# A change to a kernel

A Trainium2 kernel in raw Bass. Each change is traced through the code before it is run; then its result is given, and at the end why.

## The inputs

From the reference program:

~~~python
D_MODEL = 1024
BATCH = 1
SEQ = 512
DEPTH = 1
CHUNK = 64
LEFT_CHUNKS = 8
BAND = (LEFT_CHUNKS + 1) * CHUNK
N_HEADS = 8
HEAD_DIM = 64
D_ATTN = N_HEADS * HEAD_DIM
REL_CLIP = 128
D_CONV = 512
CONV_WIDTH = 31
N_BRANCH = 2
D_IN = 3 * D_ATTN + 2 * D_CONV + N_BRANCH * D_MODEL
D_FF = 2816
EPS = 1e-6
DEPTH_2 = 2
Q_BLOCK = 128
N_MIXERS = 2
N_RET_LAYERS = (DEPTH_2 + 1) // 2
N_DIFF_LAYERS = DEPTH_2 // 2
MIX_WIDTH = D_MODEL
MEM_LEN = 256
MEM_HEADS = 4
MEM_HEAD_DIM = 64
MEM_WIDTH = MEM_HEADS * MEM_HEAD_DIM
MAIN_WIDTH = MIX_WIDTH - MEM_WIDTH
RET_HEADS = 6
RET_V_DIM = MAIN_WIDTH // RET_HEADS
RET_QK_DIM = RET_V_DIM // 2
DIFF_HEADS = 6
DIFF_HEAD_DIM = MAIN_WIDTH // (2 * DIFF_HEADS)
DIFF_V_DIM = 2 * DIFF_HEAD_DIM
IN_WIDTH = 3 * MAIN_WIDTH + MEM_WIDTH
FFN_DIM = -(-8 * D_MODEL // (3 * 256)) * 256
_drawn_inputs = setup_inputs
def setup_inputs(seed=0):
    out = dict(first_inputs(seed))
    for name, value in second_inputs(seed + 1).items():
        if name != "x":
            out[name + "_2"] = value
    return out
def setup_inputs(seed=0):
    import zlib
    import numpy as np
    out = dict(_drawn_inputs(seed))
    spreads = {}
    factors = {'ffn2_norm_post': 2.824,
     'attn_norm_w_2': 3.184,
     'mem_norm_w_2': 8.0,
     'mem_q_norm_w_2': 8.0,
     'mem_k_norm_w_2': 8.0,
     'ret_gn_w_2': 8.0,
     'diff_q_norm_w_2': 8.0,
     'diff_k_norm_w_2': 8.0,
     'diff_lambda_q2_2': 8.0,
     'diff_lambda_k2_2': 8.0,
     'diff_subln_w_2': 181.729,
     'ffn_norm_w_2': 4.082,
     'diff_lambda_q1_2': 3.849}
    for name, (base, spread) in spreads.items():
        noise = np.random.default_rng([zlib.crc32(name.encode()), seed]).standard_normal(out[name].shape)
        drawn = base * np.exp(spread * noise) if base else spread * noise
        out[name] = __import__('jax').numpy.asarray(drawn.astype(out[name].dtype))
    for name, factor in factors.items():
        out[name] = (out[name] * factor).astype(out[name].dtype)
    return out
~~~

## The kernel

This version passes the check below. Parts that the changes do not touch are left out, as marked.

~~~python
from contextlib import ExitStack
import math
import numpy as np
import concourse.bass as bass
from concourse import mybir
F32 = mybir.dt.float32
F32R = mybir.dt.float32r
ALU = mybir.AluOpType
ACT = mybir.ActivationFunctionType
AX_X = mybir.AxisListType.X
P = 128
S = 512
D = 1024
ND = D // P
# ... lines 15 to 18 left out
MEM = 256
NMT = MEM // P
NEG = -1e30
HEADS, HD = 8, 64
CH = 512 // P
TAPS = 31
PAD = TAPS - 1
RET_H, DIFF_H, MEM_H = 6, 6, 4
# ... lines 27 to 33 left out
AHEAD = 3
LAG = 4
GU = 2 * NF
F1_GU = 0
# ... lines 38 to 41 left out
MX_OUT = MX_AO + 4
F2_GU = MX_OUT + ND
# ... lines 44 to 60 left out
NCOLS = _columns()
SEL64_AT = 2 * P
NCONST = 2 * P + 2
def shape_constants():
# ... lines 65 to 70 left out
    spread = np.zeros((12, 6, P), np.float32)
# ... lines 72 to 76 left out
    dist = np.abs(u[None, :] - p[:, None]).astype(np.float32)
    seen = (u[None, :] // 64) >= (p[:, None] // 64)
    decay = np.where(seen[None], np.exp(log_gamma[:, None, None] * dist[None]), 0.0).astype(np.float32)
    decay *= np.float32(0.125)
    slopes = (2.0 ** (-8.0 * np.arange(1, DIFF_H + 1, dtype=np.float32) / DIFF_H)).astype(np.float32)
# ... lines 82 to 88 stand in the diff
        "decay": np.ascontiguousarray(decay.transpose(1, 0, 2)),
        "alibi": np.ascontiguousarray(alibi.transpose(1, 0, 2)),
# ... lines 91 to 99 left out
    plan = [[] for _ in range(N_IN1)]
# ... lines 101 to 112 left out
def beside_layer0():
    plan = [[] for _ in range(N_IN2)]
    plan[3] = [("mv", 0), ("mv", 1), ("sq", "mk0", 0), ("sq", "mk0", 1), ("stat", "mk0", 0), ("stat", "mk0", 1), ("root", "mk0")]
    plan[4] = [("rows", "mk0"), ("out", "mk0", 0), ("out", "mk0", 1)]
    plan[5] = [("sq", "qc0", 0), ("sq", "qc0", 1), ("stat", "qc0", 0), ("stat", "qc0", 1), ("root", "qc0")]
# ... lines 118 to 125 left out
    for h, k in enumerate((12, 12, 13, 14, 15, 16)):
        plan[k].append(("stat", "o0", h))
    plan[16].append(("root", "o0"))
# ... lines 129 to 138 stand in the diff
    plan[3] = [("mv", 0), ("mv", 1), ("sq", "mk1", 0), ("sq", "mk1", 1), ("stat", "mk1", 0), ("stat", "mk1", 1), ("root", "mk1")]
    plan[4] = [("rows", "mk1"), ("out", "mk1", 0), ("out", "mk1", 1)]
    plan[5] = [("sq", "k1", 0), ("sq", "k1", 1), ("stat", "k1", 0), ("sq", "k1", 2), ("stat", "k1", 1), ("sq", "k1", 3),
               ("stat", "k1", 2), ("stat", "k1", 3)]
    plan[6] = [("sq", "k1", 4), ("sq", "k1", 5), ("stat", "k1", 4), ("stat", "k1", 5), ("root", "k1")]
    plan[7] = [("rows", "k1")] + [("out", "k1", i) for i in range(6)]
    plan[8] = [("lam",), ("sq", "qc1", 0), ("sq", "qc1", 1), ("stat", "qc1", 0), ("stat", "qc1", 1), ("root", "qc1")]
    for i in range(6):
        plan[9 + i].append(("sq", "q1", i))
    for it in range(MEM_H * TT + LAG):
# ... lines 149 to 162 stand in the diff
         ("block", 0, 1), ("stat", "o1b", 0), ("block", 1, 6), ("diff", 22), ("block", 1, 7), ("block", 1, 0), ("sq", "o1b", 1), ("diff", 23),
         ("block", 1, 1), ("stat", "o1b", 1), ("root", "o1b"), ("block", 2, 6), ("diff", 24), ("rows", "o1b"), ("block", 2, 7),
         ("block", 2, 0), ("out", "o1b", 0), ("diff", 25), ("block", 2, 1), ("out", "o1b", 1), ("sq", "o1c", 0), ("diff", 26),
# ... lines 166 to 178 stand in the diff
    with ExitStack() as ctx:
        ctx.enter_context(nc.sbuf_tensor("fence", [P, 53200], F32))
        FENCE = FENCE_AT
        taken = [FENCE]
        def place(name, shape, dt, at=None):
            size = 4 * int(np.prod(shape[1:]))
            if at is None:
                at = taken[0]
                taken[0] += (size + 31) // 32 * 32
            return nc.alloc_sbuf_tensor_at(name, shape, dt, offset=at)
        def sem(name):
            return ctx.enter_context(nc.semaphore(name))
        H = place("H", [P, ND, S], F32)
# ... lines 192 to 201 left out
        MTOK = place("MTOK", [P, NMT, D], F32, tmp_at)
        COL = place("COL", [P, NCOLS], F32)
# ... lines 204 to 210 stand in the diff
        IDENT, ONES = CONST[:, 0:P], CONST[:, P:2 * P]
        KB = 2048
        AH = place("AH", [P, NF, S], F32R, arena)
        AL = place("AL", [P, NF, S], F32R, arena + NF * KB)
        FG = place("FG", [P, ND, S], F32, arena)
# ... lines 216 to 222 left out
        CPAD = 544
# ... lines 224 to 227 left out
        BIAS1 = place("BIAS1", [P, HEADS, 256], F32, arena + 38 * KB + CH * CPAD * 4)
        V2 = place("V2", [P, TT, MAIN], F32, arena + 20 * KB)
        TAB = place("TAB", [P, 6, S], F32, arena + 26 * KB)
        SB2 = place("SB2", [P, 6, S], F32, arena + 32 * KB)
        PT2 = place("PT2", [P, 2, S], F32, arena + 38 * KB)
        MKT = place("MKT", [P, NMT, MEM], F32, arena + 40 * KB)
        MV = place("MV", [P, NMT, MEM], F32, arena + 41 * KB)
        SPREAD = place("SPREAD", [P, 6, P], F32, arena + 42 * KB)
# ... lines 236 to 242 stand in the diff
        YH = place("YH", [P, 6, S], F32R, arena)
        YL0 = place("YL0", [P, 6, S], F32R, arena + 20 * KB)
        YL1 = place("YL1", [P, 6, S], F32R, arena + 6 * KB)
        YHM = place("YHM", [P, 2, S], F32R, arena + 18 * KB)
# ... lines 247 to 253 stand in the diff
        hi_ready, lo_ready, unit_done = sem("hi_ready"), sem("lo_ready"), sem("unit_done")
        tile_ready = sem("tile_ready")
        xT_done = sem("xT_done")
        h_new, xh_ready, x_ready = sem("h_new"), sem("xh_ready"), sem("x_ready")
# ... lines 258 to 263 left out
        froot_done, f_scaled = sem("froot_done"), sem("f_scaled")
# ... lines 265 to 275 left out
        qk_done, sb_done, nmax_done = sem("qk_done"), sem("sb_done"), sem("nmax_done")
        exp_done, rinv_done, p_done = sem("exp_done"), sem("rinv_done"), sem("p_done")
# ... lines 278 to 281 left out
        memh_done, meml_done, mem_ev = sem("memh_done"), sem("meml_done"), sem("mem_ev")
        mv_turned, mv_ready = sem("mv_turned"), sem("mv_ready")
        gn_sq, gn_stat, gn_root = sem("gn_sq"), sem("gn_stat"), sem("gn_root")
        gn_rec, gn_spread, gn_out = sem("gn_rec"), sem("gn_spread"), sem("gn_out")
        gn_rows, gn_row_out, gains_set = sem("gn_rows"), sem("gn_row_out"), sem("gains_set")
# ... lines 287 to 291 left out
        def col(name, i=0, rows=slice(None)):
            at, n = COLS[name]
            return COL[rows, at + i:at + i + 1]
        def view(ap):
            return ap.bitcast(F32)
# ... lines 297 to 337 left out
        def att_group_rows(A, s):
            h, i = A.steps[s]
            return slice(0, P) if A.name == "diff" else slice(64 * (h % 2), 64 * (h % 2) + 64)
        def stat_cols(A, s, c):
            k = (s % 4) * A.maps + c
# ... lines 343 to 352 stand in the diff
                ("mk0", 2, 64, MEM), ("qc0", 2, 64, S), ("o0", 6, 128, S), ("mk1", 2, 64, MEM), ("k1", 6, 64, S),
# ... lines 354 to 360 stand in the diff
                    "mk0": lambda: MKT[:, i, :], "mk1": lambda: MKT[:, i, :],
                    "o0": lambda: O2R[:, i, :], "o1a": lambda: O2[:, i, :], "o1b": lambda: O2[:, 2 + i, :],
# ... lines 363 to 372 stand in the diff
                eng.wait_ge(mem_ev, 4 * int(name[2]) + i + 1)
            elif name[0] in "qk":
# ... lines 375 to 379 left out
            else:
                eng.wait_ge(oh_done, atts["diff"].g0 + {"a": 0, "b": 2, "c": 4}[name[2]] + i + 1)
# ... lines 382 to 387 left out
        SUMS_ON_DVE = (1, 2, 3)
        LO_POOL = [MX_IN + k for k in range(22, 36)] + [LAYER0 + LAYER_UNITS + 4 + k for k in range(14, 24)]
# ... lines 390 to 396 stand in the diff
        def _(sp):
            def x_quarter(i):
                part = slice(2 * P * i, 2 * P * (i + 1))
# ... lines 400 to 407 stand in the diff
                slot = RAW[:, j, :]
                if len(src.shape) == 3:
                    slot = slot.rearrange("p (t n) -> p t n", n=src.shape[2])
                sp.dma_start(slot, src).then_inc(raw_in[j], 16)
            def tile_src(w, n):
                return w.rearrange("(t p) n -> p t n", p=P)[:, :, bass.ts(n, P)]
            def tiles(w, n0, count, u0):
# ... lines 415 to 423 left out
                for k in range(count // 4 * 4, count):
                    load(u0 + k, (u0 + k) % RING, tile_src(w, n0 + k))
# ... lines 426 to 433 stand in the diff
                if u0 == 0:
                    body(0, True)
                    lo = 1
# ... lines 437 to 439 left out
                rows = wd.rearrange("(t p) n -> t p n", p=P)
# ... lines 441 to 495 left out
            def lo(u):
                pool.wait_ge(hi_ready, u + 1)
                pool.wait_ge(lo_ready, u)
                nc.gpsimd.tensor_tensor(WLO[:, u % RING, :], RAW[:, u % RING, :], view(WHI[:, u % RING, :]), ALU.subtract).then_inc(lo_ready, 1)
# ... lines 500 to 528 left out
        def _(act):
            def hi(u, j=None):
                if isinstance(u, int):
                    if u >= UNITS:
                        return
                    j = u % RING
                    act.wait_ge(raw_in[j], 16 * (u // RING + 1))
                    if u >= RING:
                        act.wait_ge(unit_done, u - RING + 1)
                nc.scalar.activation(WHI[:, j, :], RAW[:, j, :], ACT.Copy).then_inc(hi_ready, 1)
# ... lines 539 to 564 left out
            def ffn_act(f, s, u0, after_gu=None, in_down=None):
                T0 = NF * f
                def body(i):
                    first = isinstance(i, int)
# ... lines 569 to 602 left out
            def post_root(p):
                four = 1 if p == 1 else 4
                act.wait_ge(fstat_done, ND * (p + 1))
                nc.scalar.activation(RT[:, :], bank[7 if p == 1 else 0][:, 0:TT], ACT.Sqrt, scale=four / D,
                                     bias=EPSC[:, four // 4:four // 4 + 1]).then_inc(froot_done, 1)
            def down_wait(e, t8):
                def wait(eng, n):
                    if n < ND - 1:
                        eng.wait_ge(tile_ready, (ND - 1) * t8 + n + 1)
                    else:
                        eng.wait_ge(unit_done, e)
                return wait
            def attention_act(A, it):
                n = len(A.steps)
                if it < n:
                    w = att_width(A, it)
                    for c in range(A.maps):
                        nmax, total, _ = stat_cols(A, it, c)
                        act.wait_ge(nmax_done, A.m0 + it * A.maps + c + 1)
                        src = att_sb(A, it, c)[:, 0:w]
                        if A.name.startswith("mem"):
                            if it >= 4:
                                act.wait_ge(p_turned, A.s0 + it - 3)
# ... lines 626 to 632 stand in the diff
                    act.wait_ge(p_turned, A.s0 + s + 1)
# ... lines 634 to 642 left out
            def stage(phase, what):
# ... lines 644 to 654 left out
                elif kind == "sq":
                    name, i = what[1:]
                    n, size, width, t0, k, q0 = gns[name]
# ... lines 658 to 661 left out
                elif kind == "root":
# ... lines 663 to 669 stand in the diff
                    n, size, width, t0, k, q0 = gns[what[1]]
                    act.wait_ge(gn_rows, ROWED.index(what[1]) + 1)
# ... lines 672 to 674 left out
                elif kind == "out" and what[1][:2] == "o1":
                    h = {"a": 0, "b": 2, "c": 4}[what[1][2]] + what[2]
                    act.wait_ge(gn_out, gns[what[1]][5] + what[2] + 1)
# ... lines 678 to 705 left out
                elif kind == "ln_root":
                    act.wait_ge(ln_var, CH)
                    nc.scalar.activation(ACC[:, :], bank[7][:, :], ACT.Sqrt, scale=1.0 / 512, bias=EPSC[:, 0:1]).then_inc(ln_root, 1)
                elif kind == "ln_silu":
                    t = what[1]
                    act.wait_ge(ln_norm, t + 1)
                    nc.scalar.activation(CO[:, t, :], CO[:, t, :], ACT.Silu, scale=col("ln_g", t), bias=col("ln_b", t)).then_inc(ln_silu, 1)
                elif kind == "ln_hi":
# ... lines 714 to 725 stand in the diff
                post_square(0, n, wait)
# ... lines 727 to 771 left out
            def mem_sums(layer):
                act.wait_ge(mem_in, 16 * (layer + 1))
                for t in range(NMT):
                    if t:
                        act.wait_ge(mem_ss, NMT * layer + t)
                    nc.scalar.activation(SQ[:, :, :].rearrange("p a n -> p (a n)"), MTOK[:, t, :], ACT.Square,
                                         accum_out=LAM[:, 6 + t:7 + t]).then_inc(mem_ss, 1)
                act.wait_ge(mem_ss, NMT * (layer + 1))
                nc.scalar.activation(LAM[:, 6:8], LAM[:, 6:8], ACT.Sqrt, scale=1.0 / D, bias=EPSC[:, 0:1]).then_inc(mem_root, 1)
            ffn_act(1, 2, F2_GU, lambda: mem_load(0), lambda: mem_sums(0))
            for layer in range(2):
# ... lines 783 to 788 left out
                    post_root(2)
# ... lines 790 to 796 stand in the diff
                    if layer:
# ... lines 798 to 831 left out
        def _(dve):
            def lo(u, j=None):
                if isinstance(u, int):
                    if u >= UNITS:
                        return
                    if u in LO_POOL:
                        return
                    j = u % RING
                    dve.wait_ge(hi_ready, u + 1)
                    if u - 1 in LO_POOL:
                        dve.wait_ge(lo_ready, u)
                nc.vector.tensor_tensor(WLO[:, j, :], RAW[:, j, :], view(WHI[:, j, :]), ALU.subtract).then_inc(lo_ready, 1)
# ... lines 844 to 849 left out
            def site_dve(s, n):
                dve.wait_ge(xh_ready, ND * s + n + 1)
                nc.vector.scalar_tensor_tensor(out=XL[:, n, :], in0=H[:, n, :], scalar=col(SITES[s], n), in1=view(XH[:, n, :]),
                                               op0=ALU.mult, op1=ALU.subtract).then_inc(x_ready, 1)
# ... lines 854 to 868 left out
            def ffn_dve(f, s, u0, in_down=None):
# ... lines 870 to 873 left out
                def body(i):
                    first = isinstance(i, int)
# ... lines 876 to 911 left out
            def post_gain(p, n, name):
                dve.wait_ge(fsq_done, ND * p + n + 1)
                nc.vector.tensor_scalar(FG[:, n, :], bank[MIX_BANK[n] if p == 1 else n][:, :], col(name, n), None, ALU.mult).then_inc(fg_done, 1)
            def post_update(p, s, early=()):
                dve.wait_ge(fg_done, ND * (p + 1))
# ... lines 917 to 934 stand in the diff
                def ready(n):
                    if n < ND - 1:
                        dve.wait_ge(tile_ready, (ND - 1) * t8 + n + 1)
                    else:
                        dve.wait_ge(unit_done, e)
                return ready
            def attention_dve(A, it):
                n = len(A.steps)
# ... lines 943 to 949 stand in the diff
                        dve.wait_ge(bias_masked, 1)
                    if A.name == "diff":
                        dve.wait_ge(tab_in, 32)
                if it < n:
                    h, i = A.steps[it]
                    w = att_width(A, it)
                    for c in range(A.maps):
                        m = A.m0 + it * A.maps + c
                        nmax, total, rinv = stat_cols(A, it, c)
                        src = bank[2 + (it * A.maps + c) % 2][:, 0:w]
                        scale = att_scale(A, it, c)
                        dve.wait_ge(qk_done, m + 1)
                        if is_mem:
                            if it >= 4:
                                dve.wait_ge(exp_done, m - 3)
                            nc.vector.tensor_reduce(nmax, src, AX_X, ALU.max, negate=True).then_inc(sb_done, 1)
                            dve.wait_ge(sb_done, m + 1)
                            nc.vector.tensor_scalar(nmax, nmax, scale, None, ALU.mult).then_inc(nmax_done, 1)
                            continue
                        sb = att_sb(A, it, c)
                        if it >= 4:
# ... lines 971 to 986 stand in the diff
                if 0 <= s < n:
                    w = att_width(A, s)
                    m = A.m0 + s * A.maps
                    for c in range(A.maps):
                        _, total, rinv = stat_cols(A, s, c)
                        dve.wait_ge(exp_done, m + c + 1)
                        nc.vector.reciprocal(rinv, total).then_inc(rinv_done, 1)
# ... lines 994 to 996 left out
                    if A.maps == 1:
                        nc.vector.tensor_scalar(p0, p0, r0, None, ALU.mult).then_inc(p_done, 1)
# ... lines 999 to 1006 left out
                if s >= 0 and s % A.per_group == A.per_group - 1 and A.name != "diff":
                    g = s // A.per_group
                    high, low = (OH1[:, g, :], OL1[:, g, :]) if A.name == "b1" else (YHM[:, g, :], YLM[:, g, :])
# ... lines 1010 to 1014 left out
            def stage(phase, what):
# ... lines 1016 to 1049 left out
                elif kind == "ret" and what[1] < RET_H * TT:
# ... lines 1051 to 1059 left out
                    nc.vector.tensor_tensor(SB2[:, k % 3, 0:w], bank[2 + k % 2][:, 0:w], TAB[:, h, 0:w], ALU.mult).then_inc(ret_decayed, 1)
                elif kind == "ln_sum" and what[1] == CH - 1:
                    dve.wait_ge(ln_sum, 1)
                    for t in range(CH):
                        nc.vector.scalar_tensor_tensor(out=CO[:, t, :], in0=bank[7][:, :], scalar=-1.0 / 512, in1=CO[:, t, :],
                                                       op0=ALU.mult, op1=ALU.add).then_inc(ln_cent, 1)
# ... lines 1066 to 1068 left out
                elif kind == "ln_norm":
                    dve.wait_ge(ln_rstd, 1)
                    for t in range(CH):
                        nc.vector.tensor_tensor(CO[:, t, :], CO[:, t, :], ACC[:, :], ALU.mult).then_inc(ln_norm, 1)
                elif kind == "ln_hi":
# ... lines 1074 to 1094 stand in the diff
            inverse("p0", froot_done, 1)
            lo(MX_IN + AHEAD)
            post_update(0, 1)
            def evacuate(phase, s, u_in, k, order):
# ... lines 1099 to 1103 left out
                for j in (range(last + 1) if k == last else [k]):
                    dve.wait_ge(unit_done, u_in + j + 1)
                    nc.vector.tensor_tensor(U[:, order[j], :], bank[unit_bank(j)][:, :], R[:, :], ALU.mult).then_inc(ev, 1)
# ... lines 1107 to 1169 left out
            def mem_scale(layer):
# ... lines 1171 to 1173 left out
                for t in range(NMT):
                    nc.vector.tensor_scalar(MTOK[:, t, :], MTOK[:, t, :], LAM[:, 6 + t:7 + t], None, ALU.mult).then_inc(mem_norm, 1)
            ffn_dve(1, 2, F2_GU, lambda: mem_scale(0))
            for layer in range(2):
# ... lines 1178 to 1183 left out
                else:
                    ready = down_ready(u0, 2)
                    for n in range(ND):
                        ready(n)
                        nc.vector.tensor_tensor(H[:, n, :], H[:, n, :], bank[n][:, :], ALU.add).then_inc(h_new, 1)
# ... lines 1189 to 1195 stand in the diff
                else:
                    for n in range(ND):
# ... lines 1198 to 1202 left out
                for m in range(4):
                    dve.wait_ge(unit_done, u0 + m + 1)
                    dst = MKT[:, m, :] if m < NMT else MVT[:, m - NMT, :]
                    nc.vector.tensor_copy(dst, bank[MEM_BANK[m]][:, 0:MEM]).then_inc(mem_ev, 1)
# ... lines 1207 to 1232 left out
        def _(pe):
# ... lines 1234 to 1249 left out
            def pair(u, banks, xh, xl, before):
                for k in range(ND):
                    before(k)
                    for m in range(2):
# ... lines 1254 to 1256 left out
                        if k == ND - 1:
                            mm.then_inc(unit_done, 1)
# ... lines 1259 to 1262 left out
                mm.then_inc(stat_done, 1)
            def spread(norm, b):
# ... lines 1265 to 1281 stand in the diff
                with pe.Fori(1, NF // 2) as i:
                    body(i)
                v0 = u0 + GU
                def down(k, j, order, start, stop, tiles):
                    pe.wait_ge(lo_ready, v0 + k + 1)
                    for n in order:
# ... lines 1288 to 1294 stand in the diff
                for n in (4, 5, 6, 7, 0, 1, 2, 3):
                    if n == 0:
                        pe.wait_ge(g_scaled, T0 + NF)
                        pe.wait_ge(u_scaled, T0 + NF)
                    mm = split_product(v0 % RING, P * n, AH[:, 0, :], AL[:, 0, :], bank[n][:, :], True, False)
                mm.then_inc(unit_done, 1)
                down(1, (v0 + 1) % RING, range(ND), False, False, False)
                with pe.Fori(0, (NF - 6) // 4) as i:
                    for k in range(2, 6):
                        pe.wait_ge(lo_ready, i * 4 + (v0 + k + 1))
                        for n in range(ND):
                            mm = split_product((v0 + k) % RING, P * n, AH[:, i * 4 + k, :], AL[:, i * 4 + k, :], bank[n][:, :], False, False)
                        mm.then_inc(unit_done, 1)
                pe.wait_ge(al_ready, T0 + NF)
                for k in range(NF - 4, NF):
                    down(k, (v0 + k) % RING, range(ND), False, k == NF - 1, k == NF - 1)
            def post_stat(p, n):
                b = 7 if p == 1 else 0
                pe.wait_ge(fsq_done, ND * p + n + 1)
                if n == 0 and p != 1:
                    pe.wait_ge(fg_done, ND * p + 1)
                for t in range(TT):
# ... lines 1317 to 1323 stand in the diff
                if it == 0 and A.name != "b1":
                    name = "k1" if A.name == "diff" else "mk" + A.name[3]
                    pe.wait_ge(gn_out, gns[name][5] + gns[name][0])
# ... lines 1327 to 1332 stand in the diff
                        m = A.m0 + it * A.maps + c
                        k = it * A.maps + c
                        if k >= 2:
                            pe.wait_ge(exp_done if A.name.startswith("mem") else sb_done, m - 1)
                        elif m >= 2:
                            pe.wait_ge(exp_done, A.m0)
# ... lines 1339 to 1364 left out
            def stage(phase, what):
# ... lines 1366 to 1383 left out
                elif kind == "stat":
                    name, i = what[1:]
                    n, size, width, t0, k, q0 = gns[name]
# ... lines 1387 to 1418 left out
                elif kind == "ret":
                    it = what[1]
                    if it < RET_H * TT:
                        h, j = it // TT, it % TT
                        w = S - P * j
                        rows = slice(64 * (h % 2), 64 * (h % 2) + 64)
# ... lines 1425 to 1458 left out
                elif kind == "block":
# ... lines 1460 to 1462 left out
                    if k == 6:
# ... lines 1464 to 1466 left out
                        if n >= 2 and layer:
                            pe.wait_ge(sb_done, atts["diff"].m0 + 2 * DIFF_H * TT)
# ... lines 1469 to 1472 left out
                    elif k < 6:
                        pe.wait_ge(mx_ready, ND + 6 * layer + k + 1)
# ... lines 1475 to 1490 stand in the diff
                    b = unit_bank(k)
# ... lines 1492 to 1529 left out
            for n in range(2, ND):
# ... lines 1531 to 1533 left out
                if n == 2:
# ... lines 1535 to 1557 stand in the diff
                    tile_unit(u, u % RING, bank[MEM_BANK[m]][:, 0:MEM], MH, ML)
# ... lines 1559 to 1562 left out
                if layer:
                    pe.wait_ge(oh_done, atts["diff"].g0 + DIFF_H)
                    pe.wait_ge(gn_out, gns["o1c"][5] + 1)
                for n in range(4, ND):
# ... lines 1567 to 1569 left out
                    mm.then_inc(unit_done, 1)
# ... lines 1571 to 1577 left out
def pack_columns(inputs):
    def tiles(a):
# ... lines 1580 to 1592 left out
        "mem": tiles(inputs["mem_norm_w_2"]),
# ... lines 1594 to 1596 left out
        "dk": halves(inputs["diff_k_norm_w_2"]), "subln": tiles(inputs["diff_subln_w_2"]),
# ... lines 1598 to 1601 left out
    return np.ascontiguousarray(np.concatenate([parts[name] for name in COLS], 1))
# ... lines 1603 to 1620 left out
~~~

## The check

Each version is built for the chip and then run in the instruction-level simulator with its race detector on. The run must end, and the outputs must be finite and agree with the reference within bounds. A version can fail by a data race, a semaphore race, a deadlock, NaN or inf, wrong values, a read of memory that it has not written, or a refusal by the build. The simulator fills memory that was never written with NaN and refuses most reads of bytes that still belong to an earlier tile.

## Change 1, to the kernel above

~~~diff
--- before.py
+++ after.py
@@ -82,7 +82,7 @@
     rel = u - 384
     dist = np.abs(p[:, None] - rel[None, :]).astype(np.float32)
     seen = np.floor_divide(rel[None, :], 64) <= (p[:, None] // 64)
-    alibi = np.where(seen[None], -slopes[:, None, None] * dist[None], np.float32(NEG)).astype(np.float32)
+    alibi = np.float32(8.0) * np.where(seen[None], -slopes[:, None, None] * dist[None], np.float32(NEG)).astype(np.float32)
     return {
         "const": const,
         "spread": spread.reshape(12, 6 * P),
@@ -129,10 +129,10 @@
     plan[17].append(("rows", "o0"))
     for h in range(RET_H):
         plan[17].append(("out", "o0", h))
-        if h < 4:
-            plan[18].append(("silu", h))
-            plan[19].append(("gated", h))
-    plan[19].append(("silu", 4))
+    for h in range(3):
+        plan[17].append(("silu", h))
+    plan[18] = [("silu", 3)] + [("gated", h) for h in range(4)]
+    plan[19] = [("silu", 4), ("gated", 4)]
     return plan
 def beside_layer1():
     plan = [[] for _ in range(N_IN2)]
@@ -149,14 +149,16 @@
         plan[9 + it // 4].append(("mem1", it))
     for i in range(6):
         plan[9 + i].append(("stat", "q1", i))
-    plan[14].append(("root", "q1"))
+    plan[14] = [("sq", "q1", 5), ("stat", "q1", 5), ("root", "q1"), ("rows", "q1"), ("out", "q1", 0), ("out", "q1", 1)]
     for h in range(5):
         steps = [("diff", TT * h + i) for i in range(TT)]
         plan[15 + h] = steps[:2] + [("turn", h)] + steps[2:]
+        if h < 4:
+            plan[15 + h].insert(1, ("out", "q1", 2 + h))
     plan[19] = [("sq", "o1a", 0), ("sq", "o1a", 1), ("diff", 16), ("stat", "o1a", 0), ("stat", "o1a", 1), ("diff", 17),
                 ("root", "o1a"), ("turn", 4), ("diff", 18), ("rows", "o1a"), ("out", "o1a", 0), ("diff", 19), ("out", "o1a", 1)]
     return plan
-TAIL0 = [("block", 0, k) for k in (6, 7)] + [("silu", 5), ("gated", 4)] + [("block", 0, k) for k in (0, 1, 2, 3)] + \
+TAIL0 = [("silu", 5)] + [("block", 0, k) for k in (6, 7, 0, 1, 2, 3)] + \
         [("gated", 5), ("low", 5), ("block", 1, 6), ("block", 1, 7), ("block", 0, 4), ("block", 1, 0), ("block", 1, 1), ("block", 0, 5)] + \
         [("block", 1, k) for k in (2, 3, 4, 5)] + [("block", n, k) for n in (2, 3) for k in (6, 7, 0, 1, 2, 3, 4, 5)]
 TAIL1 = [("block", 0, 6), ("block", 0, 7), ("diff", 20), ("turn", 5), ("low", 1), ("sq", "o1b", 0), ("block", 0, 0), ("diff", 21),
@@ -166,13 +168,15 @@
          ("low", 3), ("block", 3, 6), ("block", 3, 7), ("diff", 27), ("block", 3, 0), ("sq", "o1c", 1), ("stat", "o1c", 0), ("block", 3, 1),
          ("block", 0, 2), ("block", 1, 2), ("stat", "o1c", 1), ("root", "o1c"),
          ("block", 2, 2), ("block", 3, 2), ("block", 0, 3), ("rows", "o1c"), ("block", 1, 3), ("out", "o1c", 0),
-         ("block", 2, 3), ("out", "o1c", 1), ("low", 5), ("block", 3, 3), ("block", 0, 4), ("block", 1, 4), ("block", 2, 4), ("block", 3, 4),
-         ("block", 0, 5), ("block", 1, 5), ("block", 2, 5), ("block", 3, 5)]
+         ("block", 2, 3), ("out", "o1c", 1), ("low", 5), ("block", 3, 3), ("block", 0, 4), ("block", 1, 4), ("block", 0, 5),
+         ("block", 2, 4), ("block", 1, 5), ("block", 3, 4), ("block", 2, 5), ("block", 3, 5)]
 def unit_bank(k):
     return (1, 2, 3, 0)[k] if k < 4 else 1 - k % 2
 def out_bank(n):
     return (1, 0)[n] if n < 2 else n
 MEM_BANK = (3, 4, 5, 6)
+def turn_bank(layer, k):
+    return 4 + k % 4 if layer == 0 else k % 4
 MIX_BANK = (4, 5, 6, 0, 1, 2, 3, 4)
 SPREAD_SLOT = [3, 2, 2]
 def build(nc, d, out):
@@ -204,7 +208,7 @@
         CONST = place("CONST", [P, NCONST], F32)
         EPSC = place("EPSC", [P, 3], F32)
         RT = place("RT", [P, TT], F32)
-        PG = place("PG", [P, 3], F32)
+        PG = place("PG", [P, 2], F32)
         STAT = place("STAT", [P, 32], F32)
         LAM = place("LAM", [P, 8], F32)
         arena = taken[0]
@@ -236,7 +240,6 @@
         YLM = place("YLM", [P, 2, S], F32R, arena + 42 * KB + 3072)
         GR = place("GR", [P, 48], F32, arena + 44 * KB + 3072)
         RQC = place("RQC", [P, 16], F32, arena + 44 * KB + 3072 + 192)
-        RQD = place("RQD", [P, 48], F32, arena + 44 * KB + 3072 + 256)
         MVT = place("MVT", [P, NMT, MEM], F32, arena + 38 * KB)
         MH = place("MH", [P, ND, MEM], F32R, arena + 20 * KB)
         ML = place("ML", [P, ND, MEM], F32R, arena + 24 * KB)
@@ -247,7 +250,7 @@
         O2 = place("O2", [P, 6, S], F32, arena + 12 * KB)
         O2R = place("O2R", [P, 6, S], F32, arena + 6 * KB)
         bank = [ctx.enter_context(nc.psum_tensor(f"bank{i}", [P, S], F32)) for i in range(8)]
-        const_in = sem("const_in")
+        const_in, col_in = sem("const_in"), sem("col_in")
         eps_set = sem("eps_set")
         x_in = [sem(f"x_in{i}") for i in range(4)]
         raw_in = [sem(f"raw_in{i}") for i in range(RING)]
@@ -343,10 +346,8 @@
             return STAT[:, k:k + 1], STAT[:, 8 + k:9 + k], STAT[:, 16 + k:17 + k]
         def att_scale(A, s, c):
             h, i = A.steps[s]
-            if A.name == "b1":
+            if A.name in ("b1", "diff"):
                 return 0.125
-            if A.name == "diff":
-                return RQD[:, 12 * i + 2 * h + c:12 * i + 2 * h + c + 1]
             return RQC[:, 4 * i + h:4 * i + h + 1]
         gns, t0, q0 = {}, 0, 0
         for k, (name, n, size, width) in enumerate((
@@ -354,7 +355,7 @@
                 ("qc1", 2, 64, S), ("q1", 6, 64, S), ("o1a", 2, 128, S), ("o1b", 2, 128, S), ("o1c", 2, 128, S))):
             gns[name] = (n, size, width, t0, k, q0)
             t0 += n
-            if name not in ("qc0", "qc1", "q1"):
+            if name not in ("qc0", "qc1"):
                 q0 += n
         def gn_tile(name, i):
             return {"qc0": lambda: U[:, 18 + i, :], "qc1": lambda: U[:, 18 + i, :],
@@ -363,10 +364,10 @@
                     "o1c": lambda: O2[:, 4 + i, :], "q1": lambda: U[:, i, :], "k1": lambda: U[:, 6 + i, :]}[name]()
         def gn_gain(name, i):
             return {"mk0": lambda: PG[:, 0:1], "mk1": lambda: PG[:, 1:2], "o0": lambda: col("ret_gn", i),
-                    "k1": lambda: PG[:, 2:3]}.get(name, lambda: LAM[:, 5:6])()
+                    "q1": lambda: col("dq"), "k1": lambda: col("dk")}.get(name, lambda: LAM[:, 5:6])()
         def gn_table(name):
             n, size, width, t0, k, q0 = gns[name]
-            to = RQC if name in ("qc0", "qc1") else RQD if name == "q1" else GR
+            to = RQC if name in ("qc0", "qc1") else GR
             return to[:, 0:2 * n * (width // P)]
         def gn_source(eng, name, i):
             if name[:2] == "mk":
@@ -390,7 +391,7 @@
         E0 = [0, N_IN1, N_IN1 + N_IN2]
         def v_place(phase, a):
             return (V1 if phase == 0 else V2)[:, :, P * a:P * a + P]
-        ROWED = ["mk0", "o0", "mk1", "k1", "o1a", "o1b", "o1c"]
+        ROWED = ["mk0", "o0", "mk1", "k1", "q1", "o1a", "o1b", "o1c"]
         PLAN1, PLAN2, TAIL = beside_mixer(), [beside_layer0(), beside_layer1()], [TAIL0, TAIL1]
         block = ctx.enter_context(nc.Block())
         @block.sync
@@ -400,8 +401,6 @@
                 sp.dma_start(XTOK[:, :, part], d["x"][0].rearrange("(t p) n -> p t n", p=P)[:, :, part]).then_inc(x_in[i], 16)
             sp.dma_start(CONST[:, :], d["const"]).then_inc(const_in, 16)
             x_quarter(0)
-            sp.dma_start(COL[:, :], d["cols"]).then_inc(const_in, 16)
-            x_quarter(1)
             def load(u, j, src):
                 if not isinstance(u, int) or u >= RING:
                     sp.wait_ge(lo_ready, u - RING + 1)
@@ -426,8 +425,10 @@
             def ffn(wg, wu, up0, wd, u0):
                 def body(i, first):
                     for k in range(4):
-                        if u0 == 0 and first and k in (1, 2):
-                            x_quarter(k + 1)
+                        if u0 == 0 and first and k == 2:
+                            sp.dma_start(COL[:, :], d["cols"]).then_inc(col_in, 16)
+                            for q in (1, 2, 3):
+                                x_quarter(q)
                         w, off = (wg, 0) if k % 2 == 0 else (wu, up0)
                         load(u0 + i * 4 + k, (u0 + k) % RING, tile_src(w, off + i * 2 + k // 2))
                 lo = 0
@@ -626,7 +627,8 @@
                             nc.scalar.activation(src, bank[2 + it % 2][:, 0:w], ACT.Exp, scale=att_scale(A, it, c), bias=nmax,
                                                  accum_out=total).then_inc(exp_done, 1)
                         else:
-                            nc.scalar.activation(src, src, ACT.Exp, bias=nmax, accum_out=total).then_inc(exp_done, 1)
+                            nc.scalar.activation(src, src, ACT.Exp, scale=0.125 if A.name == "diff" else 1.0, bias=nmax,
+                                                 accum_out=total).then_inc(exp_done, 1)
                 s = it - 3
                 if 0 <= s < n:
                     w = att_width(A, s)
@@ -663,7 +665,7 @@
                     name = what[1]
                     n, size, width, t0, k, q0 = gns[name]
                     act.wait_ge(gn_stat, t0 + n)
-                    scale, eps = (1.0, 2) if name[0] == "q" else (1.0 / size, 0)
+                    scale, eps = (1.0, 2) if name[:2] == "qc" else (1.0 / size, 0)
                     table = gn_table(name)
                     nc.scalar.activation(table, bank[7][:, 0:table.shape[1]], ACT.Sqrt, scale=scale, bias=EPSC[:, eps:eps + 1]).then_inc(gn_root, 1)
                 elif kind == "rows":
@@ -714,12 +716,14 @@
                     t = what[1]
                     act.wait_ge(ln_silu, t + 1)
                     nc.scalar.activation(CNH[:, t, :], CO[:, t, :], ACT.Copy).then_inc(ln_hi, 1)
-            for u in range(AHEAD):
-                hi(u)
-            act.wait_ge(const_in, 32)
+            hi(0)
+            hi(1)
+            act.wait_ge(col_in, 16)
             act.wait_ge(eps_set, 3)
             for n in range(ND):
                 site_act(0, n)
+                if n == 5:
+                    hi(2)
             ffn_act(0, 0, F1_GU)
             wait = down_wait(MX_IN, 0)
             for n in range(ND):
@@ -790,7 +794,7 @@
                 hi(u0 + AHEAD)
                 for k in range(ND):
                     act.wait_ge(mem_turned, ND * layer + k + 1)
-                    nc.scalar.mul(MH[:, k, :], bank[4 + k % 2][:, 0:MEM], col("mem", k)).then_inc(memh_done, 1)
+                    nc.scalar.mul(MH[:, k, :], bank[turn_bank(layer, k)][:, 0:MEM], col("mem", k)).then_inc(memh_done, 1)
                 s = 3 + 2 * layer
                 for n in range(ND):
                     site_split(s, n)
@@ -917,18 +921,21 @@
                 dve.wait_ge(spread_done, NORMS.index(f"p{p}") + 1)
                 rms = bank[7 if p == 1 else 0]
                 early = list(early)
+                def scale(n):
+                    nc.vector.tensor_tensor(FG[:, n, :], FG[:, n, :], rms[:, :], ALU.mult).then_inc(f_scaled, 1)
+                scale(0)
                 for n in range(0, ND, 2):
-                    for m in (n, n + 1):
-                        nc.vector.tensor_tensor(FG[:, m, :], FG[:, m, :], rms[:, :], ALU.mult).then_inc(f_scaled, 1)
                     dve.wait_ge(f_scaled, ND * p + n + 1)
                     dve.wait_ge(h_new, ND * s + n)
                     nc.vector.tensor_tensor(H[:, n, :], H[:, n, :], FG[:, n, :], ALU.add).then_inc(h_new, 1)
                     if n:
-                        site_dve(s, n - 2)
                         site_dve(s, n - 1)
+                    scale(n + 1)
+                    if n + 2 < ND:
+                        scale(n + 2)
+                    site_dve(s, n)
                     if n >= 4 and early:
                         lo(early.pop(0))
-                site_dve(s, ND - 2)
                 site_dve(s, ND - 1)
                 site_sums(s)
             def down_ready(e, t8):
@@ -943,7 +950,8 @@
                 is_mem = A.name.startswith("mem")
                 if it == 0:
                     if A.name != "b1":
-                        dve.wait_ge(gn_rec, gns["q1" if A.name == "diff" else "qc" + A.name[3]][4] + 1)
+                        if is_mem:
+                            dve.wait_ge(gn_rec, gns["qc" + A.name[3]][4] + 1)
                         dve.wait_ge(p_turned, A.s0)
                     else:
                         dve.wait_ge(v_turned, 4)
@@ -971,16 +979,17 @@
                             dve.wait_ge(p_turned, A.s0 + it - 3)
                         if c and it >= 2:
                             dve.wait_ge(p_done, A.s0 + it - 1)
-                        if A.name == "b1":
-                            near = min(w, 256)
-                            if w > near:
-                                nc.vector.tensor_scalar(sb[:, 0:w - near], src[:, 0:w - near], scale, BIAS1[:, h, 0:1],
-                                                        ALU.mult, ALU.add)
-                            nc.vector.scalar_tensor_tensor(out=sb[:, w - near:w], in0=src[:, w - near:w], scalar=scale,
-                                                           in1=BIAS1[:, h, 256 - near:256], op0=ALU.mult, op1=ALU.add).then_inc(sb_done, 1)
-                        else:
-                            nc.vector.scalar_tensor_tensor(out=sb[:, 0:w], in0=src, scalar=scale, in1=TAB[:, h, S - w:S],
-                                                           op0=ALU.mult, op1=ALU.add).then_inc(sb_done, 1)
+                        if A.name == "diff":
+                            nc.vector.tensor_tensor_reduce(sb[:, 0:w], src, TAB[:, h, S - w:S], 1.0, -3e38, ALU.add, ALU.max, nmax).then_inc(sb_done, 1)
+                            dve.wait_ge(sb_done, m + 1)
+                            nc.vector.tensor_scalar(nmax, nmax, -0.125, None, ALU.mult).then_inc(nmax_done, 1)
+                            continue
+                        near = min(w, 256)
+                        if w > near:
+                            nc.vector.tensor_scalar(sb[:, 0:w - near], src[:, 0:w - near], scale, BIAS1[:, h, 0:1],
+                                                    ALU.mult, ALU.add)
+                        nc.vector.scalar_tensor_tensor(out=sb[:, w - near:w], in0=src[:, w - near:w], scalar=scale,
+                                                       in1=BIAS1[:, h, 256 - near:256], op0=ALU.mult, op1=ALU.add).then_inc(sb_done, 1)
                         dve.wait_ge(sb_done, m + 1)
                         nc.vector.tensor_reduce(nmax, sb[:, 0:w], AX_X, ALU.max, negate=True).then_inc(nmax_done, 1)
                 s = it - 1
@@ -1074,21 +1083,25 @@
                     t = what[1]
                     dve.wait_ge(ln_hi, t + 1)
                     nc.vector.tensor_tensor(CNL[:, t, :], CO[:, t, :], view(CNH[:, t, :]), ALU.subtract).then_inc(ln_lo, 1)
-            for u in range(AHEAD):
-                lo(u)
-            dve.wait_ge(const_in, 32)
+            for n in range(ND):
+                if n == 2:
+                    lo(0)
+                    lo(1)
+                    dve.wait_ge(col_in, 16)
+                dve.wait_ge(xT_done, n + 1)
+                nc.vector.tensor_copy(H[:, n, :], bank[n][:, :]).then_inc(h_new, 1)
+                if n >= 2:
+                    site_dve(0, n - 2)
+                if n == 7:
+                    lo(2)
+            site_dve(0, ND - 2)
+            site_dve(0, ND - 1)
             nc.vector.tensor_tensor(PG[:, 0:1], col("mq0"), col("mk0"), ALU.mult).then_inc(gains_set, 1)
             nc.vector.tensor_tensor(PG[:, 1:2], col("mq1"), col("mk1"), ALU.mult).then_inc(gains_set, 1)
-            nc.vector.tensor_tensor(PG[:, 2:3], col("dq"), col("dk"), ALU.mult).then_inc(gains_set, 1)
-            dve.wait_ge(gains_set, 3)
+            dve.wait_ge(gains_set, 2)
             nc.vector.tensor_tensor(LAM[0:64, 0:1], col("lq1", 0, slice(0, 64)), col("lk1", 0, slice(0, 64)), ALU.mult).then_inc(lam_prod, 1)
             nc.vector.tensor_tensor(LAM[0:64, 1:2], col("lq2", 0, slice(0, 64)), col("lk2", 0, slice(0, 64)), ALU.mult).then_inc(lam_prod, 1)
-            for n in range(ND):
-                dve.wait_ge(xT_done, n + 1)
-                nc.vector.tensor_copy(H[:, n, :], bank[n][:, :]).then_inc(h_new, 1)
-                if n:
-                    site_dve(0, n - 1)
-            site_dve(0, ND - 1)
+            dve.wait_ge(const_in, 16)
             ffn_dve(0, 0, F1_GU)
             for n in range(ND):
                 post_gain(0, n, "f1_post")
@@ -1189,7 +1202,7 @@
                 lo(u0 + AHEAD)
                 for k in range(ND):
                     dve.wait_ge(memh_done, ND * layer + k + 1)
-                    nc.vector.scalar_tensor_tensor(out=ML[:, k, :], in0=bank[4 + k % 2][:, 0:MEM], scalar=col("mem", k), in1=view(MH[:, k, :]),
+                    nc.vector.scalar_tensor_tensor(out=ML[:, k, :], in0=bank[turn_bank(layer, k)][:, 0:MEM], scalar=col("mem", k), in1=view(MH[:, k, :]),
                                                    op0=ALU.mult, op1=ALU.subtract).then_inc(meml_done, 1)
                 if layer == 0:
                     post_update(2, 3, (u0 + 1 + AHEAD, u0 + 2 + AHEAD))
@@ -1265,17 +1278,22 @@
                 k = NORMS.index(norm)
                 pe.wait_ge(diag_done, TT * (k + 1))
                 nc.tensor.matmul(bank[b][:, :], ONES, ACC[:, :], start=True, stop=True).then_inc(spread_done, 1)
-            def ffn_pe(f, s, u0):
+            def ffn_pe(f, s, u0, p=None, turn_x=None):
                 T0 = NF * f
                 def body(i):
                     for k in range(4):
                         pe.wait_ge(g_scaled if k % 2 == 0 else u_scaled, i * 2 + (T0 + k // 2 - 1))
                         tile_unit(i * 4 + (u0 + k), (u0 + k) % RING, bank[k][:, :], XH, XL)
                 def arrived(k):
+                    if turn_x and k in (1, 3):
+                        turn_x(k + 3)
+                        turn_x(k + 4)
                     pe.wait_ge(x_ready, ND * s + k + 1)
                     if k == 0:
                         pe.wait_ge(h_new, ND * s + 2)
                 pair(u0, (0, 1), XH, XL, arrived)
+                if turn_x:
+                    pe.wait_ge(h_new, ND)
                 tile_unit(u0 + 2, (u0 + 2) % RING, bank[2][:, :], XH, XL)
                 site_stat(s)
                 tile_unit(u0 + 3, (u0 + 3) % RING, bank[3][:, :], XH, XL, None, [("spread", f"s{s}")])
@@ -1288,7 +1306,13 @@
                         mm = split_product(j, P * n, AH[:, k, :], AL[:, k, :], bank[n][:, :], start, stop)
                         if tiles and n < ND - 1:
                             mm.then_inc(tile_ready, 1)
-                    mm.then_inc(unit_done, 1)
+                        if n == ND - 1:
+                            mm.then_inc(unit_done, 1)
+                        if tiles and p is not None and n >= 3:
+                            post_stat(p, n - 3)
+                    if tiles and p is not None:
+                        for n in range(ND - 3, ND):
+                            post_stat(p, n)
                 pe.wait_ge(al_ready, T0 + NF - 2)
                 pe.wait_ge(rstd_done, s + 1)
                 pe.wait_ge(lo_ready, v0 + 1)
@@ -1317,7 +1341,7 @@
                     mm = nc.tensor.matmul(bank[b][:, t:t + 1], SQ[:, n % 2, P * t:P * t + P], ONES[:, 0:1],
                                           start=n == 0 and t == 0, stop=n == ND - 1, skip_group_check=True)
                 mm.then_inc(fstat_done, 1)
-                if n == ND - 1:
+                if n == ND - 1 and p != 2:
                     spread(f"p{p}", b)
             def attention_pe(A, it):
                 n = len(A.steps)
@@ -1327,6 +1351,8 @@
                 if it < n:
                     h, i = A.steps[it]
                     w = att_width(A, it)
+                    if i == 0 and A.name == "diff":
+                        pe.wait_ge(gn_out, gns["q1"][5] + h + 1)
                     if i == 0:
                         pe.wait_ge(ev, {"b1": 16 + h // 2, "mem0": E0[1] + 3, "mem1": E0[2] + 7, "diff": E0[2] + 8 + h}[A.name] + 1)
                     for c in range(A.maps):
@@ -1475,16 +1501,18 @@
                     mm = split_product((w0 + n) % RING, P * k, y_hi(layer, k), y_lo(layer, k), bank[out_bank(n)][:, :], k == 6, k == 5)
                     if k == 5:
                         mm.then_inc(unit_done, 1)
-            pe.wait_ge(const_in, 32)
-            for n in range(ND):
+            pe.wait_ge(const_in, 16)
+            def turn_x(n):
                 if n % 2 == 0:
                     pe.wait_ge(x_in[n // 2], 16)
                 for t in range(TT):
                     mm = nc.tensor.transpose(bank[n][:, P * t:P * t + P], XTOK[:, t, P * n:P * n + P], IDENT)
                 mm.then_inc(xT_done, 1)
-            ffn_pe(0, 0, F1_GU)
-            for n in range(ND):
-                post_stat(0, n)
+            turn_x(0)
+            turn_x(1)
+            turn_x(2)
+            turn_x(3)
+            ffn_pe(0, 0, F1_GU, 0, turn_x)
             def projection(phase, s, u_in, plan, v_unit, n_v):
                 last = {}
                 for k in range(len(plan)):
@@ -1535,23 +1563,24 @@
                     post_stat(1, 0)
                 post_stat(1, n - 1)
             post_stat(1, ND - 1)
-            ffn_pe(1, 2, F2_GU)
-            for n in range(ND):
-                post_stat(2, n)
+            ffn_pe(1, 2, F2_GU, 2)
             for layer in range(2):
                 u0 = LAYER0 + layer * LAYER_UNITS
                 s = 3 + 2 * layer
                 pe.wait_ge(mem_norm, NMT * (layer + 1))
                 if layer == 0:
                     pe.wait_ge(fg_done, ND * 3)
-                else:
-                    pe.wait_ge(h_new, ND * (s + 1))
                 for k in range(ND):
-                    if k >= 2:
-                        pe.wait_ge(meml_done, ND * layer + k - 1)
+                    if layer:
+                        pe.wait_ge(h_new, ND * s + min(k, 3) + 1)
+                    if k == 4 and layer == 0:
+                        spread("p2", 0)
+                    if k >= 4:
+                        pe.wait_ge(meml_done, ND * layer + k - 3)
                     for t in range(NMT):
-                        mm = nc.tensor.transpose(bank[4 + k % 2][:, P * t:P * t + P], MTOK[:, t, P * k:P * k + P], IDENT)
+                        mm = nc.tensor.transpose(bank[turn_bank(layer, k)][:, P * t:P * t + P], MTOK[:, t, P * k:P * k + P], IDENT)
                     mm.then_inc(mem_turned, 1)
+                pe.wait_ge(h_new, ND * (s + layer))
                 pe.wait_ge(meml_done, ND * (layer + 1))
                 for m in range(4):
                     u = u0 + m
~~~

### Trace

1. Hunks in order.
- `alibi` times 8.
- Layer-0 plans 17 to 19 and `TAIL0`: silu and gated moved earlier.
- Layer-1 plan 14 rebuilt, `("out","q1",2+h)` put in plans 15 to 18.
- `TAIL1` block order; `turn_bank`.
- `PG` 3 to 2 columns; `RQD` removed.
- `col_in` split from `const_in`.
- diff scale 0.125; `q1` counted in `q0`, `ROWED`, `GR`, gain `dq`.
- SP: COL and x quarters 1 to 3 sent before unit 2.
- ACT: Exp scale, root scale for q1, start order, mem banks.
- DVE: `post_update` order, `tensor_tensor_reduce`, start order.
- PE: `turn_x` inside `pair`, `post_stat` inside the last `down`, `spread("p2")` delayed, mem transposes over four banks.

2. Start, SP: loads 0 and 1, then COL, quarters 1, 2, 3, then loads 2 and 3. Units below RING take no wait, so nothing blocks. `const_in` now reaches 16. The printed waits of 32 on ACT, DVE and PE are replaced by `col_in` 16 or `const_in` 16. Each semaphore has one DMA. Pool's early lines are left out.

3. Start, can PE and DVE block each other? PE does turn_x 0 to 3 in banks 0 to 3. `arrived(0)` needs `x_ready` 1 and `h_new` 2. DVE copies H0, H1, does lo(0), lo(1), copies H2, then `site_dve(0,0)`, which ACT's site 0 feeds. PE multiplies k=0; `arrived(1)` does turns 4 and 5 before waiting. DVE at n=4 needs `xT_done` 5: met. At `arrived(3)` turns 6 and 7 are issued; that needs only `x_ready` 3, given by `site_dve(0,2)` at n=4. lo(2) at n=7 needs hi(2), behind ACT site 5, which needs `h_new` 6: met. The chain moves.

4. Same place, banks. `pair` accumulates in 0 and 1 after `h_new` 2, so the copies out are done. Turns go to 4 to 7, other banks. Units 2, 3 and the stats start after `pe.wait_ge(h_new, ND)`. Closed.

5. Gains: `gains_set` gets 2 increments and the printed wait is 2. `PG[:, 2:3]` has no printed reader left, since k1 uses `col("dk")`. 12 and 8 bytes both round to 32, so the arena does not move.

6. `post_update`: scales are issued 0; 1,2; 3,4; 5,6; 7. At n=2 the wait is `f_scaled` 3, met, and `h_new` +2, met by the odd-tile add, whose scale 1 is issued. Sites run 0; 1,2; 3,4; 5,6; 7, each behind `xh_ready`, which stands behind `h_new` of that tile. At n=4, `site_dve(s,4)` needs `h_new` +5, just added. The early lo calls at n=4 and n=6 come with more adds and scales released than before, so they gain no new cycle. The odd adder's code is left out; `f_scaled` keeps its order.

7. `post_stat` in the last `down`. At n=3: tiles 0, 1, 2 have raised `tile_ready`; `post_stat(p,0)` waits `fsq_done` and `fg_done` ND*p+1. Does start=True in bank 0 hurt? The bank-0 group is stopped and both readers are done; the PSUM page of the Trainium skill says the clear covers that bank only, and tiles 3 to 7 use other banks. Can ACT's square 2 wait on stat 0? PE issues stat 0 before tile 4 and does not need square 2 for it. Square 7 waits for `unit_done` e, carried by the n=7 matmul, before stat 7. Closed.

8. Delayed `spread("p2",0)`: at layer 0, k=4, it waits for the diagonals. DVE's ML loop waits on `memh_done`, hence on PE. In the old order PE did this spread before any mem transpose, so the inverse must already precede the ML loop. ACT's `post_root(2)` is above its mem loop. `post_update(2,3)`, which reads it, follows ML. No cycle.

9. Mem banks. Layer 0: banks 4 to 7, free after `fg_done` 24; k=4 waits `meml_done` 1, which is the reader of bank 4, and k=7 waits 4. ML waits for MH, so both readers are covered. Layer 1: banks 0 to 3; k=0 waits `h_new` 41, k=3 waits 44, the adds that read `bank[n]`; k=4 waits `meml_done` 9 too. Then `h_new` 48 before banks 3 to 6. ACT and DVE use the same `turn_bank`. Layer 0's final wait is 24, already met.

10. Diff arithmetic. Old: row factor 1/sqrt(sum) with gain dq*dk on k. New: q times dq/rms, k times dk/rms, then 0.125; equal, as sqrt(64) = 8. Score plus 8*alibi, times 0.125, minus 0.125*max is the same exponent. A masked entry is -8e30, times 0.125 is -1e30, Exp gives 0. `scale` is 1/size and eps column 0 for q1, fitting.

11. The reduce: in0 is PSUM, in1 SBUF, outputs SBUF; one PSUM input is allowed. Seed -3e38 lies under all sums. `sb_done` is waited before `nmax` is read. Old readers of `nmax`, four steps back, are behind `p_turned` A.s0+it-3. PE reuses the score bank on `sb_done` m-1, after the bank read. Exp waits `nmax_done`. One increment each per map, as before.

12. q1 out indices. `gns` order gives q1 its six slots after k1 and before o1a; issue order is k1 (plan 7), q1 (14 to 18), o1a (19). `ROWED` agrees. `GR` needs 2*6*4 = 48 columns: it has 48. Head 0 needs out 0, in plan 14; head 1 out 1; head 5 out 5, in plan 18, used in the tail. `gn_out` gives PE order over U's rewrite. Mem1 steps end at plan 13 (it=19), so plan 14 loses nothing: sq 5 and stat 5 are restated.

13. Do the new outs collide with turns and diff steps in PSUM? The spread bank, row buffer and turn bank lines are left out. o1a outs already interleave with diff steps in plan 19, and k1 uses the same rows and outs. The turn after `("out","q1",2)` is a new neighbour whose wait is unseen; this stays the open risk.

14. Layer 0: `silu` order 0 to 5 and `gated` order 0 to 5 are kept, and each gated follows its silu. The gated tiles overwrite spent q, k and V2 places after all o0 outs, which stand behind the root over all six heads. Prior content of plans 18 and 19 would be lost by assignment; the printed lines above reach 17 only, the rest is left out. `TAIL0` has silu 5 before gated 5, and gated 4 before block (0,4).

15. `TAIL1`: the k=5 blocks stay in order n=0, 1, 2, 3, so `unit_done` rises in unit order; each (n,4) precedes (n,5). `low` 5 precedes all k=5 blocks.

16. No printed line gives a fault. The riskiest new access is the x transposes issued inside an open accumulation, closed by `h_new` 2 and `h_new` ND; next is the q1 out beside turns, which rests on unseen waits. A pass is expected.

Verdict before the run: it passes the check (chance of passing: 77 in 100).

### Result

The version passed the check.

## Why change 1 passed

A near version deadlocked:

~~~text
DeadlockException: Deadlock detected!
simulate(): machine quiescent with 27 timeline(s) still parked — deadlock:
  core 0 I-1329: parked on SemWait { wait: SyncWait { sync_type: semaphore, id: 116, ant_name: Some("h_new"), wait_mode: sem_ge_imm, wait_value: Some(5), wait_reg: None }, receive_overhead_ns: 8 }
  core 0 I-13466: parked on SemWait { wait: SyncWait { sync_type: semaphore, id: 112, ant_name: Some("lo_ready"), wait_mode: sem_ge_reg, wait_value: None, wait_reg: Some("SP_tmp_135") }, receive_overhead_ns: 0 }
[cut]
~~~

From that version to this one:

~~~diff
--- before.py
+++ after.py
@@ -1286,10 +1286,10 @@
                         tile_unit(i * 4 + (u0 + k), (u0 + k) % RING, bank[k][:, :], XH, XL)
                 def arrived(k):
+                    if turn_x and k in (1, 3):
+                        turn_x(k + 3)
+                        turn_x(k + 4)
                     pe.wait_ge(x_ready, ND * s + k + 1)
                     if k == 0:
                         pe.wait_ge(h_new, ND * s + 2)
-                    if turn_x and k in (2, 4):
-                        turn_x(k + 2)
-                        turn_x(k + 3)
                 pair(u0, (0, 1), XH, XL, arrived)
                 if turn_x:
~~~

The place that could most easily break is the start, where PE turns x inside `pair` while DVE copies the tiles out and builds the operands that `pair` waits for. DVE issues `site_dve(0, n - 2)` only after copying tile n, and that copy waits `dve.wait_ge(xT_done, n + 1)`. So `x_ready` 3, from `site_dve(0, 2)`, needs `xT_done` 5, which is `turn_x(4)`.

Here `arrived(1)` calls `turn_x(4)` and `turn_x(5)` ahead of its own `pe.wait_ge(x_ready, ND * s + k + 1)`. `arrived(3)` calls turns 6 and 7 ahead of the wait for `x_ready` 4, whose producer needs only `xT_done` 6. `x_ready` 5 needs `xT_done` 7, also issued by then.

The near version called `turn_x(4)` in `arrived(2)`, after the wait for `x_ready` 3. PE waited for DVE, and DVE for that turn. Only four copies could finish, so `h_new` stopped at 4. The message shows a wait on `h_new` for 5; it is likely ACT's for tile 4, whose code is left out. The SP wait on `lo_ready` is likely downstream. The rule, that an in-order queue must issue a producer before waiting on its result, comes from the code and fits the message.

On a chip. No chip run of this version is shown, and a pass in the simulator leaves that open.

The trace in hindsight. The forecast was right. Step 3 decided it by walking `x_ready` and `xT_done` around the loop.

Step 6, "more adds and scales released than before": scales issued at n=4 are 7 against 6, but 8 in both at n=6, and the adds are no more.

Step 13, "The turn after `("out","q1",2)` is a new neighbour": `insert(1, ...)` puts it between `("diff", 0)` and `("diff", 1)`; the turn comes after.

Step 14, "`TAIL0` has ... gated 4": it stands in `plan[19]`; the order holds.

Steps 2, 6, 8, 13 and 14 rested partly on left-out lines. The pass settles in the simulator step 13's doubt about banks and row buffers, and step 14's guess about overwritten tiles.

To carry over. When producer work is moved into a consumer's wait loop on an in-order queue, check for each trip that every item the awaited engine needs was issued before that wait, counting the other engine's pipeline lag (here two tiles).
